# Moving the Strassen-style sums of x for the FFN heads from the GpSimd stream to the Vector stream

A Trainium2 kernel in raw Bass, reviewed for correctness before it was run.

## The reference

~~~python
import math
import jax, jax.numpy as jnp
from jax import lax
import numpy as np
D_MODEL = 1024
BATCH = 1
SEQ = 512
DEPTH = 2
DEC_BATCH = 8
DEC_SEQ = 8
PAST_LEN = 1024
PAGE_SIZE = 128
HEAD_DIM = 64
SWA_WIDTH = D_MODEL // 2
N_Q_HEADS = SWA_WIDTH // HEAD_DIM
N_KV_HEADS = 2
Q_PER_KV = N_Q_HEADS // N_KV_HEADS
KV_WIDTH = N_KV_HEADS * HEAD_DIM
WINDOW = 128
ROPE_THETA = 500000.0
ROT_DIM = HEAD_DIM // 4
POOL_WINDOWS = (2, 4, 8, 16)
N_POOL_GROUPS = 4
POOL_WIDTH = D_MODEL // 4
POOL_GROUP = POOL_WIDTH // N_POOL_GROUPS
POOL_STATE = max(POOL_WINDOWS) - 1
N_MEM = 256
N_X_HEADS = 4
X_WIDTH = N_X_HEADS * HEAD_DIM
N_BRANCH = 3
IN_COLS = POOL_WIDTH + SWA_WIDTH + 2 * KV_WIDTH + X_WIDTH + N_BRANCH * D_MODEL
SPLITS = (POOL_WIDTH,
          POOL_WIDTH + SWA_WIDTH,
          POOL_WIDTH + SWA_WIDTH + KV_WIDTH,
          POOL_WIDTH + SWA_WIDTH + 2 * KV_WIDTH,
          POOL_WIDTH + SWA_WIDTH + 2 * KV_WIDTH + X_WIDTH)
D_FF = 256 * math.ceil(8 * D_MODEL / 3 / 256)
ALPHA = (2 * DEPTH) ** 0.25
BETA = (8 * DEPTH) ** -0.25
LN_EPS = 1e-5
kernel_name = "hybrid_pool_swa_cross_macaron_step"
F32 = jnp.float32
def _layer_norm(x, g, b):
    xf = x.astype(F32)
    mu = jnp.mean(xf, axis=-1, keepdims=True)
    var = jnp.mean(jnp.square(xf - mu), axis=-1, keepdims=True)
    return ((xf - mu) * lax.rsqrt(var + LN_EPS) * g.astype(F32) + b.astype(F32)).astype(x.dtype)
def _swiglu(x, w_gate, w_up, w_down):
    return (jax.nn.silu(x @ w_gate) * (x @ w_up)) @ w_down
def _rope_partial(x, pos):
    half = ROT_DIM // 2
    inv_freq = jnp.power(ROPE_THETA, -jnp.arange(half, dtype=F32) * (2.0 / ROT_DIM))
    ang = pos.astype(F32)[:, None] * inv_freq[None, :]
    cos = jnp.cos(ang)[:, None, :]
    sin = jnp.sin(ang)[:, None, :]
    xr = x[..., :ROT_DIM].astype(F32)
    x1, x2 = xr[..., :half], xr[..., half:]
    rot = jnp.concatenate([x1 * cos - x2 * sin, x2 * cos + x1 * sin], axis=-1).astype(x.dtype)
    return jnp.concatenate([rot, x[..., ROT_DIM:]], axis=-1)
def _sink_attention(q, k, v, sink, mask):
    s = jnp.einsum('...qhgd,...khd->...hgqk', q, k).astype(F32) * (HEAD_DIM ** -0.5)
    s = jnp.where(mask, s, -jnp.inf)
    sink_l = sink.astype(F32).reshape(N_KV_HEADS, Q_PER_KV)[:, :, None, None]
    m = jnp.maximum(jnp.max(s, axis=-1, keepdims=True), sink_l)
    p = jnp.exp(s - m)
    denom = jnp.sum(p, axis=-1, keepdims=True) + jnp.exp(sink_l - m)
    return jnp.einsum('...hgqk,...khd->...qhgd', (p / denom).astype(v.dtype), v)
def _swa_prompt(q, k, v, sink):
    b, s = q.shape[:2]
    nb = s // WINDOW
    qb = q.reshape(b, nb, WINDOW, N_KV_HEADS, Q_PER_KV, HEAD_DIM)
    kb = k.reshape(b, nb, WINDOW, N_KV_HEADS, HEAD_DIM)
    vb = v.reshape(b, nb, WINDOW, N_KV_HEADS, HEAD_DIM)
    pad = jnp.zeros_like(kb[:, :1])
    kk = jnp.concatenate([jnp.concatenate([pad, kb[:, :-1]], axis=1), kb], axis=2)
    vv = jnp.concatenate([jnp.concatenate([pad, vb[:, :-1]], axis=1), vb], axis=2)
    i = jnp.arange(WINDOW)[:, None]
    j = jnp.arange(2 * WINDOW)[None, :]
    rel = i + WINDOW - j
    blk = jnp.arange(nb)[:, None, None]
    mask = (rel >= 0) & (rel < WINDOW) & ((blk > 0) | (j >= WINDOW))
    o = _sink_attention(qb, kk, vv, sink, mask[None, :, None, None])
    return o.reshape(b, s, SWA_WIDTH)
def _swa_sample(q, k, v, cache_k, cache_v, sink, start):
    b, l = q.shape[:2]
    nbuf = cache_k.shape[1]
    kk = jnp.concatenate([cache_k, k], axis=1)
    vv = jnp.concatenate([cache_v, v], axis=1)
    qpos = start + jnp.arange(l)
    kpos = start - nbuf + jnp.arange(nbuf + l)
    rel = qpos[:, None] - kpos[None, :]
    mask = (rel >= 0) & (rel < WINDOW) & (kpos[None, :] >= 0)
    qg = q.reshape(b, l, N_KV_HEADS, Q_PER_KV, HEAD_DIM)
    o = _sink_attention(qg, kk, vv, sink, mask)
    return o.reshape(b, l, SWA_WIDTH), kk[:, -nbuf:], vv[:, -nbuf:]
def _pool_branch(xp, prefix, start, pool_mix, pool_scale):
    b, s, _ = xp.shape
    comb = jnp.concatenate([prefix, xp], axis=1)
    cs = jnp.cumsum(comb.astype(F32), axis=1)
    cs = jnp.concatenate([jnp.zeros((b, 1, POOL_WIDTH), F32), cs], axis=1)
    pos = start + jnp.arange(s)
    means = []
    for g, w in enumerate(POOL_WINDOWS):
        lo, hi = g * POOL_GROUP, (g + 1) * POOL_GROUP
        lead = cs[:, POOL_STATE + 1:POOL_STATE + 1 + s, lo:hi]
        lag = cs[:, POOL_STATE + 1 - w:POOL_STATE + 1 - w + s, lo:hi]
        cnt = jnp.minimum(w, pos + 1).astype(F32)[None, :, None]
        means.append((lead - lag) / cnt)
    mean = jnp.concatenate(means, axis=-1)
    d = (mean - xp.astype(F32)).astype(xp.dtype).reshape(b, s, N_POOL_GROUPS, POOL_GROUP)
    y = jnp.einsum('bsgc,gcd->bsgd', d, pool_mix).reshape(b, s, POOL_WIDTH) * pool_scale
    return y, comb[:, -POOL_STATE:]
def _cross_attention(q, mem_k, mem_v):
    b, s = q.shape[:2]
    sc = jnp.einsum('bshd,bmhd->bhsm', q, mem_k).astype(F32) * (HEAD_DIM ** -0.5)
    p = jax.nn.softmax(sc, axis=-1).astype(mem_v.dtype)
    return jnp.einsum('bhsm,bmhd->bshd', p, mem_v).reshape(b, s, X_WIDTH)
def _layer(x, start, pool_prefix, cache_k, cache_v, mem_k, mem_v,
           ffn1_w_gate, ffn1_w_up, ffn1_w_down, ln1_g, ln1_b,
           w_in, pool_mix, pool_scale, attn_sink, w_br_pool, w_br_swa, w_br_cross, w_o,
           ln2_g, ln2_b, ffn2_w_gate, ffn2_w_up, ffn2_w_down, ln3_g, ln3_b):
    b, s, _ = x.shape
    positions = start + jnp.arange(s)
    x = _layer_norm(ALPHA * x + 0.5 * _swiglu(x, ffn1_w_gate, ffn1_w_up, ffn1_w_down), ln1_g, ln1_b)
    h = x @ w_in
    xp, q, k, v, xq, gates = jnp.split(h, SPLITS, axis=-1)
    q = _rope_partial(q.reshape(b, s, N_Q_HEADS, HEAD_DIM), positions)
    k = _rope_partial(k.reshape(b, s, N_KV_HEADS, HEAD_DIM), positions)
    v = v.reshape(b, s, N_KV_HEADS, HEAD_DIM)
    y_pool, new_pool = _pool_branch(xp, pool_prefix, start, pool_mix, pool_scale)
    if cache_k is None:
        y_swa = _swa_prompt(q, k, v, attn_sink)
        nbuf = min(WINDOW, s)
        new_k, new_v = k[:, -nbuf:], v[:, -nbuf:]
    else:
        y_swa, new_k, new_v = _swa_sample(q, k, v, cache_k, cache_v, attn_sink, start)
    y_x = _cross_attention(xq.reshape(b, s, N_X_HEADS, HEAD_DIM), mem_k, mem_v)
    g = jax.nn.sigmoid(gates.reshape(b, s, N_BRANCH, D_MODEL))
    merged = (g[:, :, 0] * (y_pool @ w_br_pool)
              + g[:, :, 1] * (y_swa @ w_br_swa)
              + g[:, :, 2] * (y_x @ w_br_cross))
    x = _layer_norm(ALPHA * x + merged @ w_o, ln2_g, ln2_b)
    x = _layer_norm(ALPHA * x + 0.5 * _swiglu(x, ffn2_w_gate, ffn2_w_up, ffn2_w_down), ln3_g, ln3_b)
    return x, new_k, new_v, new_pool
def setup_inputs(seed: int = 0) -> dict:
    key = jax.random.key(seed)
    ks = iter(jax.random.split(key, 40))
    def nrm(shape, scale=1.0):
        return jax.random.normal(next(ks), shape, F32) * scale
    d = {}
    d["x_prompt"] = nrm((BATCH, SEQ, D_MODEL))
    d["x_sample"] = nrm((DEC_BATCH, DEC_SEQ, D_MODEL))
    d["cache_swa_k"] = nrm((DEPTH, DEC_BATCH, min(WINDOW, PAST_LEN), N_KV_HEADS, HEAD_DIM))
    d["cache_swa_v"] = nrm((DEPTH, DEC_BATCH, min(WINDOW, PAST_LEN), N_KV_HEADS, HEAD_DIM))
    d["state_pool"] = nrm((DEPTH, DEC_BATCH, POOL_STATE, POOL_WIDTH))
    d["cache_mem_k"] = nrm((DEPTH, DEC_BATCH, N_MEM, N_X_HEADS, HEAD_DIM))
    d["cache_mem_v"] = nrm((DEPTH, DEC_BATCH, N_MEM, N_X_HEADS, HEAD_DIM))
    d["mem_prompt"] = nrm((BATCH, N_MEM, D_MODEL))
    d["w_mem_k"] = nrm((DEPTH, D_MODEL, X_WIDTH), D_MODEL ** -0.5)
    d["w_mem_v"] = nrm((DEPTH, D_MODEL, X_WIDTH), D_MODEL ** -0.5)
    d["ffn1_w_gate"] = nrm((DEPTH, D_MODEL, D_FF), D_MODEL ** -0.5)
    d["ffn1_w_up"] = nrm((DEPTH, D_MODEL, D_FF), D_MODEL ** -0.5)
    d["ffn1_w_down"] = nrm((DEPTH, D_FF, D_MODEL), BETA * D_FF ** -0.5)
    d["ln1_g"] = 1.0 + nrm((DEPTH, D_MODEL), 0.02)
    d["ln1_b"] = nrm((DEPTH, D_MODEL), 0.02)
    d["w_in"] = nrm((DEPTH, D_MODEL, IN_COLS), D_MODEL ** -0.5)
    d["pool_mix"] = nrm((DEPTH, N_POOL_GROUPS, POOL_GROUP, POOL_GROUP), POOL_GROUP ** -0.5)
    d["pool_scale"] = 1.0 + nrm((DEPTH, POOL_WIDTH), 0.1)
    d["attn_sink"] = nrm((DEPTH, N_Q_HEADS), 0.5)
    d["w_br_pool"] = nrm((DEPTH, POOL_WIDTH, D_MODEL), POOL_WIDTH ** -0.5)
    d["w_br_swa"] = nrm((DEPTH, SWA_WIDTH, D_MODEL), SWA_WIDTH ** -0.5)
    d["w_br_cross"] = nrm((DEPTH, X_WIDTH, D_MODEL), X_WIDTH ** -0.5)
    d["w_o"] = nrm((DEPTH, D_MODEL, D_MODEL), BETA * D_MODEL ** -0.5)
    d["ln2_g"] = 1.0 + nrm((DEPTH, D_MODEL), 0.02)
    d["ln2_b"] = nrm((DEPTH, D_MODEL), 0.02)
    d["ffn2_w_gate"] = nrm((DEPTH, D_MODEL, D_FF), D_MODEL ** -0.5)
    d["ffn2_w_up"] = nrm((DEPTH, D_MODEL, D_FF), D_MODEL ** -0.5)
    d["ffn2_w_down"] = nrm((DEPTH, D_FF, D_MODEL), BETA * D_FF ** -0.5)
    d["ln3_g"] = 1.0 + nrm((DEPTH, D_MODEL), 0.02)
    d["ln3_b"] = nrm((DEPTH, D_MODEL), 0.02)
    return d
def reference(x_prompt, x_sample, cache_swa_k, cache_swa_v, state_pool, cache_mem_k, cache_mem_v,
              mem_prompt, w_mem_k, w_mem_v,
              ffn1_w_gate, ffn1_w_up, ffn1_w_down, ln1_g, ln1_b,
              w_in, pool_mix, pool_scale, attn_sink, w_br_pool, w_br_swa, w_br_cross, w_o,
              ln2_g, ln2_b, ffn2_w_gate, ffn2_w_up, ffn2_w_down, ln3_g, ln3_b):
    yp, ys = x_prompt, x_sample
    bp = x_prompt.shape[0]
    pk, pv, pp, pmk, pmv = [], [], [], [], []
    sk, sv, sp = [], [], []
    for l in range(DEPTH):
        lw = (ffn1_w_gate[l], ffn1_w_up[l], ffn1_w_down[l], ln1_g[l], ln1_b[l],
              w_in[l], pool_mix[l], pool_scale[l], attn_sink[l], w_br_pool[l], w_br_swa[l],
              w_br_cross[l], w_o[l], ln2_g[l], ln2_b[l],
              ffn2_w_gate[l], ffn2_w_up[l], ffn2_w_down[l], ln3_g[l], ln3_b[l])
        mk = (mem_prompt @ w_mem_k[l]).reshape(bp, N_MEM, N_X_HEADS, HEAD_DIM)
        mv = (mem_prompt @ w_mem_v[l]).reshape(bp, N_MEM, N_X_HEADS, HEAD_DIM)
        prefix0 = jnp.zeros((bp, POOL_STATE, POOL_WIDTH), yp.dtype)
        yp, nk, nv, npool = _layer(yp, 0, prefix0, None, None, mk, mv, *lw)
        pk.append(nk); pv.append(nv); pp.append(npool); pmk.append(mk); pmv.append(mv)
        ys, nk, nv, npool = _layer(ys, PAST_LEN, state_pool[l], cache_swa_k[l], cache_swa_v[l],
                                   cache_mem_k[l], cache_mem_v[l], *lw)
        sk.append(nk); sv.append(nv); sp.append(npool)
    return (yp, ys,
            jnp.stack(pk), jnp.stack(pv), jnp.stack(pp), jnp.stack(pmk), jnp.stack(pmv),
            jnp.stack(sk), jnp.stack(sv), jnp.stack(sp))
_drawn_inputs = setup_inputs
def setup_inputs(seed=0):
    import zlib
    import numpy as np
    out = dict(_drawn_inputs(seed))
    spreads = {}
    factors = {'attn_sink': 28.533}
    for name, (base, spread) in spreads.items():
        noise = np.random.default_rng([zlib.crc32(name.encode()), seed]).standard_normal(out[name].shape)
        drawn = base * np.exp(spread * noise) if base else spread * noise
        out[name] = __import__('jax').numpy.asarray(drawn.astype(out[name].dtype))
    for name, factor in factors.items():
        out[name] = (out[name] * factor).astype(out[name].dtype)
    return out
~~~

## The kernel before

This version passed the check below.

Parts that the change does not touch are left out, as marked.

~~~python
from contextlib import ExitStack
import concourse.bass as bass
from concourse import mybir
F32 = mybir.dt.float32
F32R = mybir.dt.float32r
ALU = mybir.AluOpType
ACT = mybir.ActivationFunctionType
AX = mybir.AxisListType
L = 2
P = 128
D = 1024
KC = D // P
KP = KC // 2
T_PROMPT = 512
DEC_B, DEC_T = 8, 8
T = T_PROMPT + DEC_B * DEC_T
TH = T // 2
D_FF = 2816
FC = D_FF // P
HD = 64
WIN = 128
N_MEM = 256
N_BLK = T_PROMPT // WIN
POOL_STATE = 15
N_GATE_EARLY = 12
ALPHA = (2 * 2) ** 0.25
LN_EPS = 1e-5
NEG = -1.0e30
BY_POOL = (1, 3, 5, 6)
BY_DVE = tuple(c for c in range(KC) if c not in BY_POOL)
PAIR_MEM = 4
Q_IN = 0
Q_GATES = 5
Q_MERGE = 11
Q_WO = 21
PAIRS = 25
MERGE_STEPS = [(3, 0), (0, 4), (1, 4), (3, 1), (2, 4), (0, 5), (3, 4), (1, 5), (2, 5), (3, 5)]
MERGED = (0, 1, 4, 5, 2, 3, 6, 7)
PARTS = [(0, 1, 2), (3, 4, 5), (6, 7, 8)]
LAST = (9, 10)
SEQ = []
# ... lines 42 to 45 left out
FU = len(SEQ)
LOADS = FU + 2
HEADS = 2
SLOT = {"P1": 0, "P6": 1, "P5": 2, "P7": 3, "P2": 4, "P4": 5, "P3": 6}
EXTRA = 7
HEAD_SLOT = [(EXTRA, 4, 5, 6), (0, 2, 1, 3)]
TAIL_SLOT = [(EXTRA, 0, 2, 1, 3, 4, 5, 6), (4, EXTRA, 5, 6, 0, 2, 1, 3)]
RUN = [("H", g, w, h) for h in range(2) for g in range(HEADS) for w in range(2)]
HIGH = [("H", g, q) for g in range(HEADS) for q in range(4)]
LOW_POOL = list(HIGH)
LOW = [(HEADS, p) for p in ("P5", "P6", "P7")]
# ... lines 57 to 72 left out
RUN_AT, HIGH_AT, LOW_AT, LOW_POOL_AT = ({k: i + 1 for i, k in enumerate(o)} for o in (RUN, HIGH, LOW, LOW_POOL))
# ... lines 74 to 76 left out
QUARTER = {"P1": 0, "P4": 1, "P2": 2}
HEAD_QUARTER = (0, 2, 3, 1)
SUM = ("P5", "P6", "P7", "P3")
FORM = {"P1": 0, "P2": 1, "P3": 2, "P5": 3, "P7": 4, "P6": 5, "P4": 6}
H_FORM = {"P1": 0, "P5": 1, "P2": 2, "P6": 3, "P3": 4, "P7": 5, "P4": 6}
H_GROUPS = [[(0, 2), (2, 7)] for _ in range(FC // 2)]
# ... lines 83 to 86 left out
GROUPS = [("swa_sample",), ("cross_sample",)]
for _n in range(N_BLK):
    GROUPS += [("swa", _n, 0), ("swa", _n, 1), ("cross", _n)]
NG = len(GROUPS)
S_ORDER = ["var0"] + [("rot", i) for i in range(5)]
T_ORDER = ["mean0", "v"]
# ... lines 93 to 100 left out
S_USE = {k: i for i, k in enumerate(S_ORDER)}
T_USE = {k: i for i, k in enumerate(T_ORDER)}
NS, NT = len(S_ORDER), len(T_ORDER)
C_COS, C_SIN, C_ID, C_ROT, C_ONES = 0, T, 2 * T, 2 * T + P, 2 * T + 2 * P
C_MASK = 2 * T + 3 * P
C_MSC = C_MASK + 2 * P
C_MSN = C_MSC + P
C_INVW = C_MSN + 4 * 64
C_TAB = C_INVW + 2
NCST = C_TAB + 32
P_LN, P_MIX, P_SCALE, P_SINK, P_SROW = 0, 48, 48 + 256, 48 + 256 + 2, 48 + 256 + 10
NPAR = P_SROW + 1
XP_P = POOL_STATE + T_PROMPT
XP_S = POOL_STATE + DEC_T
TMP = XP_P + DEC_B * XP_S
def build(nc, wblk, wg, wd, wt_d, x0, mem0, cst_d, par_d, mks_d, mvs_d, kcs_d, vcs_d, sps_d,
          y_out, kT_out, v_out, poolp_out, pools_out, mk_out, mv_out, kc_out, vc_out):
    with ExitStack() as ctx:
        def sb(name, shape, dt=F32):
            return ctx.enter_context(nc.sbuf_tensor(name, [P] + shape, dt))
        def sem(name):
            return ctx.enter_context(nc.semaphore(name))
# ... lines 123 to 128 left out
        XT, WA, WB, HT, SCR = 4 * 7 * 4 * TH * 2, 24576, 28672, 3 * 7 * 4 * TH * 2, 14 * 4 * TH
        sizes = (XT, WA, WB, HT, SCR)
        base = (nc.sbuf_base + 31) // 32 * 32
        region = ctx.enter_context(nc.sbuf_tensor("region", [P, sum(sizes) // 4], F32))
        assert nc.sbuf_base == base + sum(sizes), (nc.sbuf_base, base)
        o_xt, o_wa, o_wb, o_ht, o_scr = (sum(sizes[:i]) for i in range(5))
        def at(name, off, shape, dt=F32):
            return nc.alloc_sbuf_tensor_at(name, [P] + shape, dt, offset=base + off)
        xth, xtl = at("xth", o_xt, [KP, 7, TH], F32R), at("xtl", o_xt + XT // 2, [KP, 7, TH], F32R)
        xh, xl = at("xh", o_xt, [KC, T], F32R), at("xl", o_xt + KC * T * 4, [KC, T], F32R)
        GB = o_xt + 2 * KC * T * 4
        gates = at("gates", GB, [N_GATE_EARLY * T])
        CB = GB + T * 4
# ... lines 142 to 154 left out
        x_head = [[at(f"{n}_head{f}", o_ht + (0 if f else 16384) + 2048 * i, [512], F32R)
                   for i, n in enumerate(("wh", "wl"))] for f in range(2)]
        xbh, xbl = at("xbh", o_ht + HT - KP * TH * 4, [KP, TH], F32R), at("xbl", o_wb + 20480, [KP, TH], F32R)
        hth, htl = at("hth", o_ht, [3, 7, TH], F32R), at("htl", o_ht + HT // 2, [3, 7, TH], F32R)
        MB = o_ht + 8192
# ... lines 160 to 183 left out
        u2, u3, c11, c12, c22 = (at(n, o_scr + (8 + i) * TH * 4, [TH])
                                 for i, n in enumerate(("u2", "u3", "c11", "c12", "c22")))
        tf = at("tf", o_ht + 32768, [2, 4, TH])
        assert 32768 + 2 * 4 * TH * 4 <= HT - KP * TH * 4
        lnstd = at("lnstd", o_scr + 8 * TH * 4, [T])
        lnsum = at("lnsum", o_scr + 12 * TH * 4, [T])
# ... lines 190 to 193 left out
        pair = [ctx.enter_context(nc.psum_tensor(f"pair{i}", [P, 2, 512], F32)) for i in range(2)]
        S = ctx.enter_context(nc.psum_tensor("S", [P, 2, 512], F32))
        TP = ctx.enter_context(nc.psum_tensor("TP", [P, 2, 512], F32))
# ... lines 197 to 205 left out
        def two(ap):
            return ap.rearrange("p (h t) -> p h t", h=2)
        cst_in, x_in, par_in = sem("cst_in"), sem("x_in"), sem("par_in")
        mem_in = [sem("mem_in0"), sem("mem_in1")]
        raw_in = [sem("raw_in0"), sem("raw_in1")]
# ... lines 211 to 222 left out
        h_ready, h_hi, h_lo = sem("h_ready"), sem("h_hi"), sem("h_lo")
        xf_hi, xf_lo, xf_full = sem("xf_hi"), sem("xf_lo"), sem("xf_full")
        xt_sums, xt_hi, xt_lo = sem("xt_sums"), sem("xt_hi"), sem("xt_lo")
        head_silu, head_out, tail_add = sem("head_silu"), sem("head_out"), sem("tail_add")
        pair_free = [sem("pair_free0"), sem("pair_free1")]
# ... lines 228 to 277 left out
        def x_form(parts, h, c):
            forms, b12 = parts
            return b12[:, c // 2, :] if h and c % 2 == 0 else forms[:, c // 2, c % 2 + h, :]
        def slot(parts, prod, n):
            return slot_at(parts, SLOT[prod], n)
# ... lines 283 to 304 left out
        def x_full_count(l):
            return (l + 1) * 2 * len(BY_DVE)
        def xf_full_count(l, n, h, c):
            return (2 * l + n - 1) * 2 * KC + h * KC + c + 1
        def squares(h, c):
# ... lines 310 to 346 left out
        def _(sp):
# ... lines 348 to 353 left out
            def load_unit(l, f, u):
# ... lines 355 to 368 left out
                elif SEQ[u][0] == "G":
                    src, n = wg[fb * FC + SEQ[u][1]], 4 * P * KP
                else:
                    src, n = wd[(fb * len(PARTS) + SEQ[u][1]) * 4 + SEQ[u][2]], 4 * P * pairs_of(SEQ[u])
# ... lines 373 to 376 left out
            load_pair(1)
            sp.dma_start(x[:, :, :], x0).then_inc(x_in, 16)
            load_pair(2)
            sp.dma_start(cst[:, :], cst_d).then_inc(cst_in, 16)
# ... lines 381 to 389 left out
            for l in range(L):
                for u in range(2, LOADS):
                    load_unit(l, 0, u)
                    if u == 6 and l > 0:
                        sp.wait_ge(xf_full, xf_full_count(l - 1, 2, 1, KC - 1))
                        sp.dma_start(par[:, :], par_d[l]).then_inc(par_in, 16)
                    if u == 8:
# ... lines 397 to 438 left out
            for h in range(2):
                sp.wait_ge(xf_full, xf_full_count(L - 1, 2, h, KC - 1))
                sp.dma_start(y_out[:, :, half(h)], x[:, :, half(h)]).then_inc(final_out, 16)
            sp.wait_ge(final_out, 32)
            sp.wait_ge(stored, (2 + 7) * L * 16)
        @block.scalar
        def _(act):
# ... lines 446 to 495 left out
            def round_sums(fb, i):
                act.wait_ge(xt_sums, fb * KP + i + 1)
                nc.scalar.activation(xth[:, i, 3:7, :], tf[:, i % 2, :, :], ACT.Copy).then_inc(xt_hi, 1)
            def round_hidden(fb, n, group):
                forms = slice(*H_GROUPS[n][group])
# ... lines 501 to 509 left out
            for l in range(L):
                for what in range(2):
# ... lines 512 to 517 left out
                    if (l, what) == (1, 0):
                        act.wait_ge(x_in, 16)
                        for h in range(2):
                            for c in range(KC):
# ... lines 522 to 639 left out
            def finish_x(l, n, h, c):
# ... lines 641 to 643 left out
                nc.scalar.activation(x[:, c, half(h)], x[:, c, half(h)], ACT.Identity,
                                     bias=norm_bias(n, c)).then_inc(xf_full, 1)
            def norm_plain(l):
                prime(ACT.Sqrt)
# ... lines 648 to 781 left out
                            round_w(qq + 1, n % 2)
                        else:
                            round_w(qq + 1, n % 2)
                            act.wait_ge(merge_sum, l * 8 + i * 4 + merge_order(mm) + 1)
                            m = i * 2 + mm
                            nc.scalar.activation(mgh[:, m * T:(m + 1) * T], tmp[:, merge_order(mm) % 2, 0:T],
                                                 ACT.Copy).then_inc(merge_hi, 1)
                for i in range(3):
                    for s in range(2):
                        round_w(pq(l, Q_WO) + i + 1, s)
                norm_head(l, 1)
                head(2 * l + 1)
                ffn(2 * l + 1)
                if l + 1 < L:
                    norm_head(l, 2)
                else:
                    norm_last(l)
        @block.vector
        def _(dve):
            def rest_w(qq, s):
                dve.wait_ge(w_hi, qq * 2 + s + 1)
                nc.vector.tensor_tensor(wl[:, s, :], raw[:, s, :], wh[:, s, :].bitcast(F32), ALU.subtract).then_inc(w_lo, 1)
            def rest_of_sum(fb, u, prod):
                n = pairs_of(SEQ[u]) * P
                dve.wait_ge(f_hi, filled(fb, u, prod))
                nc.vector.tensor_tensor(slot((loA, loB), prod, n), sum_bank(prod, n), slot((hiA, hiB), prod, n).bitcast(F32),
                                        ALU.subtract).then_inc(f_lo, 1)
            def first_sums(fb, u):
                n = pairs_of(SEQ[u]) * P
                a11_a22 = fraw[u % 2][:, 0:2 * n].rearrange("p (s n) -> p s n", s=2)
                a21 = fa[:, 0:n].unsqueeze(1).to_broadcast([P, 2, n])
                dve.wait_ge(f_a21, unit_count(fb, u))
                nc.vector.tensor_tensor(TP[:, :, 0:n], a21, a11_a22, ALU.subtract).then_inc(f_sum, 1)
            def second_sum(fb, u):
                n = pairs_of(SEQ[u]) * P
                nc.vector.tensor_tensor(fs1[:, 0:n], fraw[u % 2][:, 0:n], fs1[:, 0:n], ALU.subtract).then_inc(f_sum, 1)
            def third_sum(fb, u):
                n = pairs_of(SEQ[u]) * P
                nc.vector.tensor_tensor(fa[:, 0:n], fraw[u % 2][:, 2 * n:3 * n], fs1[:, 0:n], ALU.subtract).then_inc(f_sum, 1)
            def rest_of_sums(fb, i):
                dve.wait_ge(xt_hi, fb * KP + i + 1)
                nc.vector.tensor_tensor(xtl[:, i, 3:7, :], tf[:, i % 2, :, :], xth[:, i, 3:7, :].bitcast(F32),
                                        ALU.subtract).then_inc(xt_lo, 1)
            nc.vector.memset(eps[:, :], LN_EPS)
            nc.vector.memset(small[:, 60:62], 1.0).then_inc(small_set, 1)
            for s in range(2):
                cs = slice(4 * s, 4 * s + 4)
                dve.wait_ge(mem_hi, s + 1)
                nc.vector.tensor_tensor(meml[:, cs, :], mem[:, cs, :], memh[:, cs, :].bitcast(F32), ALU.subtract).then_inc(mem_ready, 1)
                rest_w(0, s)
            for i in range(1, PAIR_MEM):
                for s in range(2):
                    rest_w(i, s)
            for h in range(2):
                for c in range(KC):
                    dve.wait_ge(xf_hi, x_count(0, h, c))
                    nc.vector.tensor_tensor(x_form((xtl, xbl), h, c), x[:, c, half(h)],
                                            x_form((xth, xbh), h, c).bitcast(F32), ALU.subtract).then_inc(xf_lo, 1)
            def add_residual(l, m, s):
                xm = x[:, m, :]
                nc.vector.scalar_tensor_tensor(out=two(xm), in0=two(xm), scalar=ALPHA, in1=halves(pair[s]),
                                               op0=ALU.mult, op1=ALU.add).then_inc(pair_free[s], 1)
                dve.drain()
                nc.vector.tensor_tensor(lnsum[:, :], lnsum[:, :], xm, ALU.add)
                dve.drain()
            def hidden_sums(fb, j):
                dve.drain()
                if j // 2 not in LAST:
                    if j % 2 == 0:
                        last = nc.vector.tensor_tensor(hf[:, 1, :], hf[:, 7, :], hf[:, 0, :], ALU.subtract)
                    else:
                        b22 = hf[:, 4:5, :].to_broadcast([P, 2, TH])
                        nc.vector.tensor_tensor(hf[:, 3:6:2, :], hf[:, 1:8:6, :], b22, ALU.add)
                        dve.drain()
                        last = nc.vector.tensor_tensor(hf[:, 6, :], hf[:, 2, :], hf[:, 3, :], ALU.subtract)
                    if j % 2 or len(H_GROUPS[j // 2]) > 1:
                        last.then_inc(h_ready, 1)
                elif j % 2 or len(H_GROUPS[j // 2]) > 1:
                    dve.drain().then_inc(h_ready, 1)
            def rest_of_hidden(fb, n, group):
                forms = slice(*H_GROUPS[n][group])
                dve.wait_ge(h_hi, h_count(fb, n, group))
                nc.vector.tensor_tensor(htl[:, n % 3, forms, :], hf[:, forms, :],
                                        hth[:, n % 3, forms, :].bitcast(F32), ALU.subtract).then_inc(h_lo, 1)
            def head_hidden(fb, g, h):
                dve.wait_ge(head_silu, head_count(fb, g, h))
                dve.wait_ge(f_done, done(fb, "H", g, 1, h))
                nc.vector.scalar_tensor_tensor(out=hf[:, h_place(g, h), :], in0=(c11, c12)[g][:, :], scalar=0.5, in1=de[g],
                                               op0=ALU.mult, op1=ALU.mult).then_inc(head_out, 1)
            def head(fb):
                head_hidden(fb, 1, 0)
                first_sums(fb, HEADS)
                rest_of_sums(fb, 0)
                rest_of_sums(fb, 1)
                head_hidden(fb, 0, 1)
                hidden_sums(fb, 0)
                rest_of_hidden(fb, 0, 0)
                rest_of_sums(fb, 2)
                rest_of_sum(fb, HEADS, "P5")
                second_sum(fb, HEADS)
                rest_of_sums(fb, 3)
                head_hidden(fb, 1, 1)
                hidden_sums(fb, 1)
                rest_of_sum(fb, HEADS, "P6")
                third_sum(fb, HEADS)
                rest_of_sum(fb, HEADS, "P7")
                rest_of_hidden(fb, 0, 1)
            def ffn(fb):
                def onto_x(u, m, h, bank, first):
                    xm = x[:, 2 * SEQ[u][2] + m, half(h)]
                    if first and SEQ[u][1] == 0:
                        return nc.vector.scalar_tensor_tensor(out=xm, in0=xm, scalar=ALPHA, in1=bank,
                                                              op0=ALU.mult, op1=ALU.add)
                    dve.drain()
                    return nc.vector.tensor_tensor(xm, xm, bank, ALU.add)
                for u in range(HEADS, FU + 1):
                    on, more = u < FU, u + 1 < FU
                    g_old = HEADS < u and SEQ[u - 1][0] == "G"
                    d_old = HEADS < u and not g_old
                    d = on and SEQ[u][0] == "D"
                    j_old = SEQ[u - 1][1]
                    groups = H_GROUPS[j_old // 2] if g_old else []
                    r, r_old = u % 2, (u - 1) % 2
                    if g_old:
                        dve.wait_ge(al_act, 2 * g_count(fb, u - 1))
                        dve.drain()
                        nc.vector.tensor_tensor(c22[:, :], u3[:, :], de[r_old], ALU.add).then_inc(de_read, 1)
                    if d_old:
                        dve.wait_ge(f_done, done(fb, u - 1, "P7"))
                        onto_x(u - 1, 1, 1, al[r_old], True).then_inc(al_dve, 1)
                        onto_x(u - 1, 1, 1, de[r_old], False).then_inc(de_read, 1)
                    if on and u > HEADS:
                        rest_of_sum(fb, u, "P6")
                        third_sum(fb, u)
                        rest_of_sum(fb, u, "P7")
                    if g_old:
# ... lines 918 to 924 left out
                        dve.wait_ge(f_done, done(fb, u - 1, "P3"))
                        nc.vector.tensor_tensor(c12[:, :], u2[:, :], de[r_old], ALU.add).then_inc(de_free, 1)
                    if d_old:
                        dve.wait_ge(f_done, done(fb, u - 1, "P4"))
# ... lines 929 to 954 left out
            def tail_sums(fb, w, h):
                dve.wait_ge(f_done, done(fb, "T", 2 * w + 1, h))
                xw = x[:, 2 * w:2 * w + 2, half(h)]
                nc.vector.tensor_tensor(xw, xw, halves(pair[w % 2]), ALU.add).then_inc(tail_add, 1)
                if w > 0:
                    dve.drain()
                    acc = two(lnsum[:, :])
                    nc.vector.tensor_tensor(acc, x[:, 0:2, half(h)] if w == 1 else acc, xw, ALU.add)
                if w == KC // 2 - 1:
                    dve.drain().then_inc(sum_ready, 1)
            def center(l, n, h):
                dve.wait_ge(mean_done, l * 6 + (2 * n + h + 1))
                for c in range(KC):
                    nc.vector.tensor_tensor(x[:, c, half(h)], x[:, c, half(h)], TP[:, h, 0:TH], ALU.subtract).then_inc(cent, 1)
            def reciprocal(h):
                nc.vector.reciprocal(lnstd[:, half(h)], lnstd[:, half(h)])
# ... lines 971 to 981 left out
            def norm_plain(l):
                fb = 2 * l
                def rest_of_x(h, c):
                    if c in BY_DVE:
                        b = par[:, P_LN + 8 + c:P_LN + 9 + c]
                        dve.wait_ge(x_hi, x_hi_count(l, h, c))
                        nc.vector.scalar_tensor_tensor(out=xl[:, c, half(h)], in0=x[:, c, half(h)], scalar=b,
                                                       in1=xh[:, c, half(h)].bitcast(F32), op0=ALU.add,
                                                       op1=ALU.subtract).then_inc(x_lo, 1)
                center(l, 0, 0)
                tail_sums(fb, 0, 1)
# ... lines 993 to 1015 left out
            def norm_head(l, n):
                fb = 2 * l + n
                def residual(h):
                    for m, s in ((6, 0), (7, 1)):
                        xm = x[:, m, half(h)]
                        last = nc.vector.scalar_tensor_tensor(out=xm, in0=xm, scalar=ALPHA, in1=pair[s][:, h, 0:TH],
                                                              op0=ALU.mult, op1=ALU.add)
                        if h == 1:
                            last.then_inc(pair_free[s], 1)
                        dve.drain()
                        nc.vector.tensor_tensor(lnsum[:, half(h)], lnsum[:, half(h)], xm, ALU.add)
                    dve.drain().then_inc(sum_ready, 1)
                def rest_of_x(h, c):
                    dve.wait_ge(xf_hi, x_count(fb, h, c))
                    nc.vector.scalar_tensor_tensor(out=x_form((xtl, xbl), h, c), in0=x[:, c, half(h)],
                                                   scalar=par[:, P_LN + 16 * n + 8 + c:P_LN + 16 * n + 9 + c],
                                                   in1=x_form((xth, xbh), h, c).bitcast(F32), op0=ALU.add,
                                                   op1=ALU.subtract).then_inc(xf_lo, 1)
                if n == 1:
                    dve.wait_ge(half_done, l + 1)
# ... lines 1036 to 1082 left out
            for l in range(L):
# ... lines 1084 to 1094 left out
                def rope(i):
# ... lines 1096 to 1100 left out
                    dve.drain()
                    nc.vector.tensor_tensor(dst, dst, prob[0][:, 0:T], ALU.add).then_inc(rope_done, 1)
                for i in range(5):
                    rest_w(pq(l, Q_IN + 1 + i // 2), i % 2)
# ... lines 1105 to 1122 left out
                def softmax_max(i):
# ... lines 1124 to 1127 left out
                    if kind == "swa":
                        for a in range(2):
                            m = cst[:, C_MASK + f:C_MASK + 2 * P].unsqueeze(1).to_broadcast([P, 2, 2 * P - f])
                            last = nc.vector.tensor_tensor(p4[:, a, :, f:], s4[:, a, :, f:], m, ALU.add)
                        last.then_inc(s_free, 1)
                    elif kind == "swa_sample":
                        for a in range(2):
                            m = cst[:, C_MSC:C_MSC + P].unsqueeze(1).to_broadcast([P, 2, P])
                            nc.vector.tensor_tensor(p4[:, a, :, 0:P], s4[:, a, :, 0:P], m, ALU.add)
                            m = cst[:, C_MSN + a * 128:C_MSN + a * 128 + 128].rearrange("p (b k) -> p b k", b=2)
                            last = nc.vector.tensor_tensor(p4[:, a, :, P:192], s4[:, a, :, P:192], m, ALU.add)
                        last.then_inc(s_free, 1)
                    masked = kind in ("swa", "swa_sample")
# ... lines 1141 to 1146 left out
                    if masked:
                        dve.drain()
                        if kind == "swa":
# ... lines 1150 to 1152 left out
                            last = nc.vector.tensor_tensor(small[:, 4:8], small[:, 0:4],
                                                           par[:, P_SINK + 4 * kv:P_SINK + 4 * kv + 4], ALU.add)
                        else:
                            nc.vector.tensor_scalar(small[:, 0:4], small[:, 0:4], small[:, 40:41], None, ALU.min)
                            dve.drain()
                            last = nc.vector.tensor_scalar(small[:, 4:8], small[:, 0:4], par[:, P_SROW:P_SROW + 1], None, ALU.add)
                    last.then_inc(max_ready, 1)
                def softmax_div(i):
# ... lines 1161 to 1164 left out
                    if kind in ("swa", "swa_sample"):
                        nc.vector.tensor_tensor(small[:, 8:12], small[:, 8:12], small[:, 16:20], ALU.add)
                        dve.drain()
                    nc.vector.reciprocal(small[:, 20:20 + nj], small[:, 8:8 + nj])
# ... lines 1169 to 1176 left out
                def out_lo(i):
                    dve.wait_ge(y_hi, y_before(i) + 1)
                    for dst, src in out_parts(i):
                        last = nc.vector.tensor_tensor(dst(yl), src, dst(yh).bitcast(F32), ALU.subtract)
                    last.then_inc(t_free, 1)
                def pool_lo(c):
                    dve.wait_ge(y_hi, l * (NG + 2) + 4 + 2 * c + 1)
                    nc.vector.scalar_tensor_tensor(out=two(yl[:, c, :]), in0=halves(S), scalar=par[:, P_SCALE + c:P_SCALE + c + 1],
                                                   in1=two(yh[:, c, :]).bitcast(F32), op0=ALU.mult, op1=ALU.subtract).then_inc(s_free, 1)
                softmax_max(0)
                rest_w(pq(l, Q_IN + 4), 1)
# ... lines 1188 to 1197 left out
                for i in range(2):
                    for n, (what, mm) in enumerate(MERGE_STEPS):
                        qq = pq(l, Q_MERGE + n // 2) + i * 5
                        rest_w(qq + 1, n % 2)
                        if what == 3:
# ... lines 1203 to 1215 left out
                            for (b, ps, freed), out in zip(sources, part):
                                g = gates[:, (gslot + b) * T:(gslot + b + 1) * T]
                                nc.vector.scalar_tensor_tensor(out=two(out), in0=two(g), scalar=1.0, in1=halves(ps),
                                                               op0=ALU.add, op1=ALU.mult).then_inc(freed, 1)
                            dve.drain()
                            nc.vector.tensor_tensor(acc, acc, part[1], ALU.add)
                            dve.drain()
                            nc.vector.tensor_tensor(acc, acc, part[2], ALU.add).then_inc(merge_sum, 1)
                            dve.wait_ge(merge_hi, l * 8 + i * 4 + o + 1)
                            mt = slice(m * T, (m + 1) * T)
                            nc.vector.tensor_tensor(mgl[:, mt], acc, mgh[:, mt].bitcast(F32), ALU.subtract).then_inc(merge_ready, 1)
                nc.vector.memset(lnsum[:, :], 0.0)
                dve.drain()
                dve.wait_ge(x_full, x_full_count(l))
                for i in range(3):
                    for s in range(2):
                        qq = pq(l, Q_WO) + i
                        rest_w(qq + 1, s)
                        dve.wait_ge(blk_done, qq * 2 + s + 1)
                        add_residual(l, i * 2 + s, s)
                norm_head(l, 1)
                head(2 * l + 1)
                ffn(2 * l + 1)
                if l + 1 < L:
                    norm_head(l, 2)
                else:
                    norm_last(l)
        @block.gpsimd
        def _(pool):
            def finish_norm(l):
                for h in range(2):
                    for c in BY_POOL:
                        pool.wait_ge(x_hi, x_hi_count(l, h, c))
                        nc.gpsimd.tensor_tensor(xl[:, c, half(h)], x[:, c, half(h)], xh[:, c, half(h)].bitcast(F32),
                                                ALU.subtract).then_inc(x_lo_p, 1)
                for h in range(2):
                    for c in BY_DVE:
                        b = par[:, P_LN + 8 + c:P_LN + 8 + c + 1]
                        pool.wait_ge(*x_split(l, h, c))
                        nc.gpsimd.tensor_tensor(x[:, c, half(h)], x[:, c, half(h)], b.to_broadcast([P, TH]),
                                                ALU.add).then_inc(x_full, 1)
            def rest_of_quarter(fb, u, prod):
                n = pairs_of(SEQ[u]) * P
                pool.wait_ge(f_hi, filled(fb, u, prod))
                nc.gpsimd.tensor_tensor(slot((loA, loB), prod, n), quarter(u, prod, n),
                                        slot((hiA, hiB), prod, n).bitcast(F32), ALU.subtract).then_inc(f_lo_p, 1)
            def head(fb):
                for g in range(HEADS):
                    for q_no in range(4):
                        pool.wait_ge(f_hi, filled(fb, "H", g, q_no))
                        raw_q = fraw[g][:, HEAD_QUARTER[q_no] * 512:HEAD_QUARTER[q_no] * 512 + 512]
                        nc.gpsimd.tensor_tensor(head_slot(fb % 2, 1, g, q_no), raw_q, head_slot(fb % 2, 0, g, q_no).bitcast(F32),
                                                ALU.subtract).then_inc(f_lo_p, 1)
                for i in range(KP):
                    b11, b12 = x[:, 2 * i, 0:TH], x[:, 2 * i, TH:T]
                    b21, b22 = x[:, 2 * i + 1, 0:TH], x[:, 2 * i + 1, TH:T]
                    t1, t3, t2, t4 = (tf[:, i % 2, j, :] for j in range(4))
                    if fb == 0:
                        pool.wait_ge(x_in, 16)
                    else:
                        pool.wait_ge(xf_full, xf_full_count((fb - 1) // 2, (fb - 1) % 2 + 1, 1, 2 * i + 1))
                    if i >= 2:
                        pool.wait_ge(xt_lo, fb * KP + i - 1)
                    nc.gpsimd.tensor_tensor(t1, b12, b11, ALU.subtract)
                    nc.gpsimd.tensor_tensor(t3, b12, b22, ALU.add)
                    pool.drain()
                    nc.gpsimd.tensor_tensor(t2, t1, b22, ALU.add)
                    pool.drain()
                    nc.gpsimd.tensor_tensor(t4, b21, t2, ALU.subtract)
                    pool.drain().then_inc(xt_sums, 1)
            def ffn(fb):
                rest_of_quarter(fb, HEADS, "P1")
                for u in range(HEADS, FU):
                    rest_of_quarter(fb, u, "P2")
                    if u + 1 < FU:
                        rest_of_quarter(fb, u + 1, "P1")
                    rest_of_quarter(fb, u, "P4")
                for p in range(KC):
                    f = fb % 2
                    pool.wait_ge(f_hi, filled(fb, "T", p))
                    raw_p = fraw[p // 4][:, (p % 4) * 512:(p % 4) * 512 + 512]
                    nc.gpsimd.tensor_tensor(tail_slot(f, 1, p), raw_p, tail_slot(f, 0, p).bitcast(F32),
                                            ALU.subtract).then_inc(f_lo_p, 1)
            def windows(c, t0, t1):
                def view(t):
                    return (tmp[:, t, 0:XP_P].unsqueeze(1),
                            tmp[:, t, XP_P:TMP].rearrange("p (b t) -> p b t", b=DEC_B))
                src = (xpp[:, c, :].unsqueeze(1), xps[:, c, :, :])
                w, reach = 1, 0
                out = []
                bufs = [view(t0), view(t1)]
                for step in range(2 if c == 0 else 4):
                    dst = bufs[step % 2]
                    reach += w
                    for d, s in zip(dst, src):
                        n = s.shape[-1]
                        nc.gpsimd.tensor_tensor(d[:, :, reach:n], s[:, :, reach:n], s[:, :, reach - w:n - w], ALU.add)
                    pool.drain()
                    w *= 2
                    src = dst
                return bufs
            head(0)
            pool.wait_ge(cst_in, 16)
            for l in range(L):
                ffn(2 * l)
                pool.wait_ge(par_in, l * 16 + 16)
                finish_norm(l)
                pool.wait_ge(rope_done, l * 5 + 5)
                pool.wait_ge(state_in, l * 32 + 32)
                for c in range(2):
                    pool.wait_ge(pair_free[c], n_use(l, Q_IN + 4) + 2)
                    bufs = windows(c, 2, 3)
                    dp = tmp[:, c, 0:T_PROMPT]
                    ds_ = tmp[:, c, T_PROMPT:T].rearrange("p (b t) -> p b t", b=DEC_B)
                    for h in range(2):
                        a = slice(h * 64, h * 64 + 64)
                        iv = cst[a, C_INVW + c:C_INVW + c + 1]
                        wp, ws = bufs[h]
                        nc.gpsimd.tensor_scalar(dp[a, :], wp[a, 0, POOL_STATE:XP_P], iv, 0.0, ALU.mult, ALU.add)
                        nc.gpsimd.tensor_scalar(ds_[a], ws[a, :, POOL_STATE:XP_S], iv, 0.0, ALU.mult, ALU.add)
                    pool.drain()
                    for h in range(2):
                        a = slice(h * 64, h * 64 + 64)
                        wp, _ = bufs[h]
                        nc.gpsimd.tensor_tensor(dp[a, 0:16], wp[a, 0, POOL_STATE:POOL_STATE + 16],
                                                cst[a, C_TAB + 16 * c:C_TAB + 16 * c + 16], ALU.mult)
                    pool.drain()
                    nc.gpsimd.tensor_tensor(dp, dp, xpp[:, c, POOL_STATE:XP_P], ALU.subtract)
                    nc.gpsimd.tensor_tensor(ds_, ds_, xps[:, c, :, POOL_STATE:XP_S], ALU.subtract)
                    pool.drain().then_inc(diff_ready, 1)
                head(2 * l + 1)
                ffn(2 * l + 1)
# ... lines 1348 to 1350 left out
        def _(pe):
# ... lines 1352 to 1444 left out
            def product(fb, u, prod):
# ... lines 1446 to 1467 left out
                for i in range(n):
                    if unit[0] == "G":
                        form = FORM[prod]
                        if u == HEADS and form > 2:
                            pe.wait_ge(xt_lo, fb * KP + i + 1)
                        xt = xth[:, i, form, :], xtl[:, i, form, :]
                    else:
# ... lines 1475 to 1549 left out
            for l in range(L):
# ... lines 1551 to 1686 left out
                for i in range(2):
                    for n, (what, mm) in enumerate(MERGE_STEPS):
# ... lines 1689 to 1695 left out
                        o = merge_order(mm)
                        cross, pool, swa = (pair[s], (6, 7)), (S, (0, 1)), (TP, (2, 3, 4, 5))
                        for dst, tiles in (pool, cross, swa) if n == 0 else (cross, pool, swa):
                            if n == 0 and dst is pair[s]:
                                pe.wait_ge(t_free, t_count(l, ("pv", NG - 1)) + 2)
# ... lines 1701 to 1732 left out
def pack_weights(a, np):
# ... lines 1734 to 1738 left out
    for l in range(L):
        w = a["w_in"][l]
        pool, swq, k, v, xq, gate = np.split(w, [256, 768, 896, 1024, 1280], axis=1)
        early = [gate[:, b * D + m * P:b * D + (m + 1) * P] for m in range(4) for b in range(3)]
        for w in [swq[:, perm], k, v, xq, pool] + early:
            blocks += [_tiles(w, slice(c * P, (c + 1) * P), np) for c in range(w.shape[1] // P)]
        br = np.concatenate([a["w_br_pool"][l], a["w_br_swa"][l][perm], a["w_br_cross"][l]])
# ... lines 1746 to 1769 left out
def constants(np):
    f = np.float32
    c = np.zeros((P, NCST), f)
    pos = np.concatenate([np.arange(T_PROMPT), np.tile(1024 + np.arange(DEC_T), DEC_B)]).astype(f)
# ... lines 1774 to 1800 left out
def kernel(**inputs):
# ... lines 1802 to 1847 left out
    args = [nc.dram_tensor("in_" + n, v.shape, F32, kind="ExternalInput").ap() for n, v in arrays.items()]
    args += [nc.dram_tensor("out_" + n, s, F32, kind="ExternalOutput").ap() for n, s in outs.items()]
# ... lines 1850 to 1869 left out
~~~

## The change

Each feed-forward pass needs four combined forms of every pair of x chunks (`t1`, `t3`, `t2`, `t4`), staged in the two-deep buffer `tf` before ScalarE rounds them into `xth` and VectorE forms the remainders in `xtl`. The change computes these sums on VectorE in a new `sums_of_x`, interleaved with the other work of `head`, and removes the loop from GpSimd. In `head`, GpSimd is then left with only the low parts of the weights. Reuse of a `tf` buffer now follows from VectorE's program order and the existing `xt_hi` wait, so the former `xt_lo` wait is dropped.

~~~diff
--- before.py
+++ after.py
@@ -817,8 +817,22 @@
                 nc.vector.tensor_tensor(fs1[:, 0:n], fraw[u % 2][:, 0:n], fs1[:, 0:n], ALU.subtract).then_inc(f_sum, 1)
             def third_sum(fb, u):
                 n = pairs_of(SEQ[u]) * P
                 nc.vector.tensor_tensor(fa[:, 0:n], fraw[u % 2][:, 2 * n:3 * n], fs1[:, 0:n], ALU.subtract).then_inc(f_sum, 1)
+            def sums_of_x(fb, i):
+                b12, b21, b22 = x[:, 2 * i, TH:T], x[:, 2 * i + 1, 0:TH], x[:, 2 * i + 1, TH:T]
+                t1, t3, t2, t4 = (tf[:, i % 2, j, :] for j in range(4))
+                if fb == 0:
+                    dve.wait_ge(x_in, 16)
+                else:
+                    dve.wait_ge(xf_full, xf_full_count((fb - 1) // 2, (fb - 1) % 2 + 1, 1, 2 * i + 1))
+                nc.vector.tensor_tensor(t1, b12, x[:, 2 * i, 0:TH], ALU.subtract)
+                nc.vector.tensor_tensor(t3, b12, b22, ALU.add)
+                dve.drain()
+                nc.vector.tensor_tensor(t2, t1, b22, ALU.add)
+                dve.drain()
+                nc.vector.tensor_tensor(t4, b21, t2, ALU.subtract)
+                dve.drain().then_inc(xt_sums, 1)
             def rest_of_sums(fb, i):
                 dve.wait_ge(xt_hi, fb * KP + i + 1)
                 nc.vector.tensor_tensor(xtl[:, i, 3:7, :], tf[:, i % 2, :, :], xth[:, i, 3:7, :].bitcast(F32),
                                         ALU.subtract).then_inc(xt_lo, 1)
@@ -870,12 +884,16 @@
                                                op0=ALU.mult, op1=ALU.mult).then_inc(head_out, 1)
             def head(fb):
                 head_hidden(fb, 1, 0)
                 first_sums(fb, HEADS)
+                for i in range(2):
+                    sums_of_x(fb, i)
                 rest_of_sums(fb, 0)
-                rest_of_sums(fb, 1)
+                sums_of_x(fb, 2)
                 head_hidden(fb, 0, 1)
                 hidden_sums(fb, 0)
+                rest_of_sums(fb, 1)
+                sums_of_x(fb, 3)
                 rest_of_hidden(fb, 0, 0)
                 rest_of_sums(fb, 2)
                 rest_of_sum(fb, HEADS, "P5")
                 second_sum(fb, HEADS)
@@ -1265,25 +1283,8 @@
                         pool.wait_ge(f_hi, filled(fb, "H", g, q_no))
                         raw_q = fraw[g][:, HEAD_QUARTER[q_no] * 512:HEAD_QUARTER[q_no] * 512 + 512]
                         nc.gpsimd.tensor_tensor(head_slot(fb % 2, 1, g, q_no), raw_q, head_slot(fb % 2, 0, g, q_no).bitcast(F32),
                                                 ALU.subtract).then_inc(f_lo_p, 1)
-                for i in range(KP):
-                    b11, b12 = x[:, 2 * i, 0:TH], x[:, 2 * i, TH:T]
-                    b21, b22 = x[:, 2 * i + 1, 0:TH], x[:, 2 * i + 1, TH:T]
-                    t1, t3, t2, t4 = (tf[:, i % 2, j, :] for j in range(4))
-                    if fb == 0:
-                        pool.wait_ge(x_in, 16)
-                    else:
-                        pool.wait_ge(xf_full, xf_full_count((fb - 1) // 2, (fb - 1) % 2 + 1, 1, 2 * i + 1))
-                    if i >= 2:
-                        pool.wait_ge(xt_lo, fb * KP + i - 1)
-                    nc.gpsimd.tensor_tensor(t1, b12, b11, ALU.subtract)
-                    nc.gpsimd.tensor_tensor(t3, b12, b22, ALU.add)
-                    pool.drain()
-                    nc.gpsimd.tensor_tensor(t2, t1, b22, ALU.add)
-                    pool.drain()
-                    nc.gpsimd.tensor_tensor(t4, b21, t2, ALU.subtract)
-                    pool.drain().then_inc(xt_sums, 1)
             def ffn(fb):
                 rest_of_quarter(fb, HEADS, "P1")
                 for u in range(HEADS, FU):
                     rest_of_quarter(fb, u, "P2")
~~~

## The check

The check is the build for the chip, then a run in the instruction-level simulator with its race detector on. The run must end, and the outputs must be finite and agree with the reference within bounds. The ways it can end:

A. it passes
B. a data race: two accesses to the same memory (SBUF, PSUM or DRAM) that nothing orders, a PSUM bank conflict among them
C. a semaphore race: a wait that different increments can meet, or an increment or clear that is not ordered with a wait and can change what the wait sees
D. deadlock or hang: instructions wait on each other for ever, whether the build finds the cycle, the simulator stops, or the run times out
E. NaN or inf turns up in an output or on the way
F. wrong values: finite, but they differ from the reference by more than the check allows
G. a read of memory that was never written or still holds another tile's data, or an access out of bounds
H. the build refuses the kernel: no space, an operand or instruction that the hardware rules do not allow, or a check of the builder such as low-precision accumulation
I. the chip stops the program with an error

## The review, before the run

**`tf`, the two-deep staging buffer.** `sums_of_x` writes `tf[:, i % 2]`, ScalarE reads it in `round_sums`, and VectorE reads it in `rest_of_sums`.
- The old GpSimd loop guarded reuse with `pool.wait_ge(xt_lo, fb * KP + i - 1)`. The new order is sums 0, sums 1, rest 0, sums 2, …, rest 1, sums 3.
- Sums 2 overwrites buffer 0 after rest 0, which waited for `xt_hi >= fb*4+1`, so ScalarE's read is complete. Sums 3 follows rest 1 and `xt_hi >= fb*4+2` in the same way.
- VectorE's own read in rest 0 is followed by its write of `t1` in the same queue with no drain. This is write-after-read on an in-order engine. The hazard in the Trainium skill's VectorE page is read-after-write.
- The true read-after-writes (`t1` to `t2`, `t2` to `t4`) each have a `dve.drain()`. The final increment sits on a drain, so all four forms have landed before ScalarE starts.

**Old contents under `tf`.** It spans bytes 32768 to 41984 of the HT region. `htl` starts at 24192 with 8064 bytes per slot, so `tf` covers parts of slots 1 and 2.
- In `head`, `rest_of_hidden(fb, 0, ·)` writes only slot 0, which ends at 32256. Slot 1 is written in `ffn`, after rest 3. `xbh` begins at 43776, clear of `tf`.
- Earlier PE reads of this area are ordered by the same `xf_full` wait as before. For `fb == 0`, VectorE has also passed the `f_done` wait in `head_hidden(fb, 1, 0)`.

**`x`.** Reads wait for `xf_full_count(..., 1, 2 * i + 1)` or `x_in`, as on GpSimd. The next writes are `onto_x` on the same engine, later in its queue.

**Counts.** `xt_sums` rises by 4 per `fb`, from one engine, in order i = 0..3. ScalarE waits for `fb * KP + i + 1`. `xt_hi` and `xt_lo` still rise by 4, in order. The `xt_lo` waits of PE are unchanged.

**Ordering GpSimd loses.** It no longer waits for `xf_full` or `xt_lo` before `ffn`. `rest_of_quarter` waits for `f_hi` of its own slot. That follows ScalarE's write of the matching high slot, which needs the same release by PE as the low slot. `finish_norm` and `windows` keep `x_hi`, `rope_done` and `pair_free`. No remaining GpSimd access depends on the removed waits.

**Deadlock: the least trusted place.** The ScalarE body of `head` is not shown.
- VectorE now issues sums 3 only after `head_hidden(fb, 0, 1)`, which waits for `head_silu`. If ScalarE ran `round_sums(fb, 3)` before that silu, it would wait for `xt_sums` while VectorE waited for the silu.
- The old VectorE order put rest 2 and rest 3 well after `head_hidden(fb, 0, 1)`, with rest 3 behind "P5" and `second_sum`. A ScalarE order that mirrors it has round 3 after the silu.
- Round 2 may stand on either side of that silu, because sums 2 precedes `head_hidden(fb, 0, 1)`.
- Round 3 may precede the ScalarE rounding of hidden group 0, because sums 3 precedes `rest_of_hidden(fb, 0, 0)` and `h_ready` is raised earlier.
- `first_sums` still precedes every new wait, so the "P5" high part cannot be starved.
- For `xf_full`, `finish_x` waits for `normed` and `xf_lo`, which VectorE finishes in `norm_head` before `head`.
- The H runs on PE need no `xt_lo`; only forms above 2 at `u == HEADS` do. `head_hidden(fb, 1, 0)` still comes first and frees the banks for the second half.

**Legality and numerics.** Operands are fp32 in SBUF with the same shapes and start partition 0. The formulas and their order are the same. No PSUM operand is added, so no bank conflict is added. Every byte of `tf[:, i % 2]` is written before it is read.

Chances: A 82%, B 6%, C 1%, D 7%, E 0.5%, F 2%, G 0.5%, H 0.5%, I 0.5%.

Forecast: A

## The result

The version failed with a data race.

~~~text
RaceCondition: Single-core race (core 0)
WRITE(tf_97) without proper synchronization with prior op READ(tf_97) which is DVE instruction #40, but this WRITE is only synchronized with DVE instructions through #39.
Prior Instruction I-7338 : DVE TensorTensor wait:S[xt_hi]>=1 out=[dt.float32r@xtl_50_set+864:[[8064, 128], [1, 1152]]] in=[dt.float32@tf_97_set:[[2304, 128], [1, 1152]], dt.float32@xth_49_set+864:[[8064, 128], [1, 1152]]] op=AluOpType.subtract  update:S[xt_lo]++1
Current Instruction I-7340 : DVE TensorTensor wait:S[x_in]>=16 out=[dt.float32@tf_97_set:[[2304, 128], [1, 288]]] in=[dt.float32@x_set+2592:[[4608, 128], [1, 288]], dt.float32@x_set+2304:[[4608, 128], [1, 288]]] op=AluOpType.subtract 
~~~

## The repair

A later version passed the same check. Against the failing version:

~~~diff
--- before.py
+++ after.py
@@ -819,18 +819,20 @@
                 n = pairs_of(SEQ[u]) * P
                 nc.vector.tensor_tensor(fa[:, 0:n], fraw[u % 2][:, 2 * n:3 * n], fs1[:, 0:n], ALU.subtract).then_inc(f_sum, 1)
             def sums_of_x(fb, i):
                 b12, b21, b22 = x[:, 2 * i, TH:T], x[:, 2 * i + 1, 0:TH], x[:, 2 * i + 1, TH:T]
                 t1, t3, t2, t4 = (tf[:, i % 2, j, :] for j in range(4))
                 if fb == 0:
                     dve.wait_ge(x_in, 16)
                 else:
                     dve.wait_ge(xf_full, xf_full_count((fb - 1) // 2, (fb - 1) % 2 + 1, 1, 2 * i + 1))
+                if i >= 2:
+                    dve.drain()
                 nc.vector.tensor_tensor(t1, b12, x[:, 2 * i, 0:TH], ALU.subtract)
                 nc.vector.tensor_tensor(t3, b12, b22, ALU.add)
                 dve.drain()
                 nc.vector.tensor_tensor(t2, t1, b22, ALU.add)
                 dve.drain()
                 nc.vector.tensor_tensor(t4, b21, t2, ALU.subtract)
                 dve.drain().then_inc(xt_sums, 1)
             def rest_of_sums(fb, i):
                 dve.wait_ge(xt_hi, fb * KP + i + 1)
~~~

## Why

The fault is a write-after-read on `tf` inside the Vector stream, with no completion point between the two instructions.

**The two instructions.** The prior one, I-7338, waits for `S[xt_hi]>=1`, writes `xtl` at +864 and reads 1152 elements from the start of `tf`. Since 864 = 3 × 288 and `TH` is 288, this is `rest_of_sums(0, 0)`: forms 3 to 6 of pair 0, read from `tf[:, 0, :, :]`.

The current one, I-7340, waits for `S[x_in]>=16` and reads `x` at +2592 and +2304. A chunk of `x` is 576 elements, so 2304 is the start of chunk 4 and 2592 its second half. That is `x[:, 2 * i, TH:T]` minus `x[:, 2 * i, 0:TH]` with i = 2, so it is the first write of `sums_of_x(0, 2)`, into `t1`. Because `i % 2` is 0, `t1` is the first 288 elements of the buffer that I-7338 reads.

**Why nothing orders them.** The new `head` places them side by side:

`rest_of_sums(fb, 0)`
`sums_of_x(fb, 2)`

Three things might have ordered them, and none does:
- `dve.wait_ge(xt_hi, fb * KP + i + 1)` stands before the read. It proves that ScalarE has finished reading the buffer, and says nothing about VectorE's own read.
- `dve.wait_ge(x_in, 16)` stands between them, but a DMA raises `x_in`. It carries no news of VectorE's read of `tf`.
- The drains inside `sums_of_x` come after `t1` and `t3` have been issued. The last drain before the read is the one that closes `sums_of_x(0, 1)`.

The message fits this: the read is DVE instruction #40, and the write is synchronized only through #39. The read does raise `xt_lo` on completion, but VectorE never waits on it here. The earlier version did wait for it, with `pool.wait_ge(xt_lo, fb * KP + i - 1)`. The move removed that wait and relied on program order.

**The second instance.** `rest_of_sums(fb, 1)` followed directly by `sums_of_x(fb, 3)` has the same shape on buffer 1. The message names only the first pair, so that this one would be reported is not run.

**The repair.** It is one addition:

`if i >= 2:`
`    dve.drain()`

The drain stands ahead of `t1`, so VectorE finishes `rest_of_sums(fb, i - 2)` before any of the four forms is written. It covers both trips that reuse a buffer within one `head`. This is a real ordering of the two accesses and hides nothing from the checker. The hunk holds no other change.

The trips i = 0 and i = 1 need no drain. With `fb == 0` no `rest_of_sums` has read `tf` yet. With `fb > 0` the last VectorE reads of `tf` are `rest_of_sums` 2 and 3 of the previous `head`. `hidden_sums(fb, 1)`, which follows them there, begins with `dve.drain()`.

**What is not settled.** A `dve.wait_ge(xt_lo, fb * KP + i - 1)` in the same place should also order the pair, since it is the wait the GpSimd loop used; not run. The passing run of the repaired version shows that the `head` order does not deadlock and that the values are right. It does not show what the failing version would have computed.

## On a chip

Nothing shown settles whether a chip would be harmed. The Trainium skill's page "VectorE: DVE Perf Modes" reports same-engine read-after-write as unsafe without a semaphore, but gives no measurement of a write following a read. It also says that a next op that is not held starts earlier than the pipeline flush, so the overlap is not excluded, but no run on a chip is shown.

## The review in hindsight

The review found the exact pair and then waved it through: "VectorE's own read in rest 0 is followed by its write of `t1` in the same queue with no drain. This is write-after-read on an in-order engine." It assumed that issue order within one queue is enough for a write after a read. The support offered was that the skill page's measured hazard is read-after-write, but that a page gives no measurement of a hazard is no proof of safety. The check has a race detector that wants an ordering of completion.

The diff itself gave the warning. It deleted `pool.wait_ge(xt_lo, fb * KP + i - 1)`, the wait on completion of VectorE's read of `tf` that guarded reuse of the buffer, and put nothing in its place. Listing what stands between `rest_of_sums(fb, 0)` and `t1` leaves only a wait on `x_in` or `xf_full`, neither of which VectorE's read raises.

The deadlock question was named the least trusted place and took more work than this one; data races of every kind got 6%. The deadlock did not come about: the repaired version passes with the same `head` order. The count of `xt_sums` was also right.

## What to carry to other kernels

When a producer's compute instructions move onto the engine whose compute instructions also consume its buffer, as on VectorE here, the wait that guarded reuse across engines cannot be dropped on the strength of program order. Here the simulator's race detector reported a write after a read on one VectorE queue that had only issue order between them, and the version with a drain between them passed. For each buffer used again, name the drain or wait that covers the last read, and check that a wait's semaphore is raised only once that reader has completed, and not by an unrelated DMA or engine.
